# A change to a kernel

A Trainium2 kernel in Tile. Each change is traced through the code before it is run; then its result is given, and at the end why.

## The inputs

From the reference program:

~~~python
D_MODEL = 1024
BATCH = 1
SEQ = 2048
DEPTH = 1
N_META = 16
HEAD_DIM = 64
N_HEADS = D_MODEL // HEAD_DIM
N_KV_HEADS = N_HEADS // 4
GQA_GROUP = N_HEADS // N_KV_HEADS
WINDOW = 128
ATTN_BLOCK = 128
ROPE_THETA = 500000.0
ROPE_DIM = HEAD_DIM // 4
ML_HEADS = 4
ML_V_DIM = D_MODEL // ML_HEADS
ML_QK_DIM = ML_V_DIM // 2
ML_CHUNK = 64
CONV_WIDTH = 4
RMS_EPS = 1e-6
LN_EPS = 1e-6
NEG_BIG = -1e30
ATTN_WIDTH = N_HEADS * HEAD_DIM
KV_WIDTH = N_KV_HEADS * HEAD_DIM
ML_QK_WIDTH = ML_HEADS * ML_QK_DIM
ML_WIDTH = ML_HEADS * ML_V_DIM
SPLIT_SIZES = (ATTN_WIDTH, KV_WIDTH, KV_WIDTH, ATTN_WIDTH,
               2 * ML_QK_WIDTH, ML_WIDTH, ML_HEADS, ML_HEADS, ML_WIDTH, ML_WIDTH,
               D_MODEL, D_MODEL)
IN_WIDTH = sum(SPLIT_SIZES)
SPLIT_POINTS = tuple(int(c) for c in np.cumsum(SPLIT_SIZES)[:-1])
kernel_name = "hybrid_swa_sink_mlstm_gated_merge"
_drawn_inputs = setup_inputs
def setup_inputs(seed: int = 0) -> dict:
    key = jax.random.key(seed)
    ks = jax.random.split(key, 16)
    nrm = jax.random.normal
    x = nrm(ks[0], (BATCH, SEQ, D_MODEL), jnp.float32)
    meta_tokens = nrm(ks[1], (N_META, D_MODEL), jnp.float32)
    norm_pre = 1.0 + 0.01 * nrm(ks[2], (DEPTH, D_MODEL), jnp.float32)
    w_in = nrm(ks[3], (DEPTH, D_MODEL, IN_WIDTH), jnp.float32) * D_MODEL ** -0.5
    attn_sinks = 0.5 * nrm(ks[4], (DEPTH, N_HEADS), jnp.float32)
    conv_w = nrm(ks[5], (DEPTH, CONV_WIDTH, 2 * ML_QK_WIDTH), jnp.float32) * CONV_WIDTH ** -0.5
    conv_b = 0.01 * nrm(ks[6], (DEPTH, 2 * ML_QK_WIDTH), jnp.float32)
    i_bias = 0.1 * nrm(ks[7], (DEPTH, ML_HEADS), jnp.float32)
    f_bias = 3.0 + 3.0 * jax.random.uniform(ks[8], (DEPTH, ML_HEADS), jnp.float32)
    mlstm_gate_bias = jnp.concatenate([i_bias, f_bias], axis=-1)
    mlstm_head_norm = 1.0 + 0.01 * nrm(ks[9], (DEPTH, ML_WIDTH), jnp.float32)
    w_attn_out = nrm(ks[10], (DEPTH, ATTN_WIDTH, D_MODEL), jnp.float32) * ATTN_WIDTH ** -0.5
    w_mlstm_out = nrm(ks[11], (DEPTH, ML_WIDTH, D_MODEL), jnp.float32) * ML_WIDTH ** -0.5
    w_out = nrm(ks[12], (DEPTH, D_MODEL, D_MODEL), jnp.float32) * D_MODEL ** -0.5
    norm_post = 1.0 + 0.01 * nrm(ks[13], (DEPTH, D_MODEL), jnp.float32)
    return {"x": x, "meta_tokens": meta_tokens, "norm_pre": norm_pre, "w_in": w_in,
            "attn_sinks": attn_sinks, "conv_w": conv_w, "conv_b": conv_b,
            "mlstm_gate_bias": mlstm_gate_bias, "mlstm_head_norm": mlstm_head_norm,
            "w_attn_out": w_attn_out, "w_mlstm_out": w_mlstm_out, "w_out": w_out,
            "norm_post": norm_post}
def setup_inputs(seed=0):
    import zlib
    import numpy as np
    out = dict(_drawn_inputs(seed))
    spreads = {}
    factors = {'norm_pre': 3.849,
     'attn_sinks': 64.0,
     'conv_b': 64.0,
     'mlstm_head_norm': 51.111,
     'norm_post': 43.069}
    for name, (base, spread) in spreads.items():
        noise = np.random.default_rng([zlib.crc32(name.encode()), seed]).standard_normal(out[name].shape)
        drawn = base * np.exp(spread * noise) if base else spread * noise
        out[name] = __import__('jax').numpy.asarray(drawn.astype(out[name].dtype))
    for name, factor in factors.items():
        out[name] = (out[name] * factor).astype(out[name].dtype)
    return out
~~~

## The kernel

This version passes the check below. Parts that the changes do not touch are left out, as marked.

~~~python
from contextlib import ExitStack
import numpy as np
import concourse.bass as bass
import concourse.tile as tile
from concourse import mybir
from concourse._compat import with_exitstack
F32 = mybir.dt.float32
R = mybir.dt.float32r
BF = mybir.dt.bfloat16
I32 = mybir.dt.int32
AF = mybir.ActivationFunctionType
ALU = mybir.AluOpType
PSUM = bass.MemoryType.PSUM
DRAM = bass.MemoryType.DRAM
D = 1024
SEQ = 2048
NM = 16
KT = D // 128
NB = SEQ // 128
SB = 512
NH = 16
NG = 4
HD = 64
MH = 4
MV = 256
VW = MV + 2
EPS = 1e-6
HALF_BLOCKS = 8
# ... lines 29 to 32 left out
SBH = HALF_BLOCKS * 128 // SB
# ... lines 34 to 38 left out
SPLIT_LEAD = 2
C_Q, C_K, C_V, C_AZ, C_MQK, C_MV, C_I, C_F, C_O, C_MZ, C_GA, C_GM = (
# ... lines 41 to 43 left out
def _plan():
# ... lines 45 to 52 left out
    def fblock(tiles):
        plan.append(("F", tiles, sum((ft[t] for t in tiles), [])))
    def tg(g):
        cols = _r(C_Q + 256 * g, 256) + _r(C_K + 64 * g, 64) + _r(C_V + 64 * g, 64)
        if g == 0:
            cols += _r(C_I, 8)
        plan.append(("A", g, cols))
    def th(h):
# ... lines 61 to 77 stand in the diff
    tt, stt, ts = V.tensor_tensor, V.scalar_tensor_tensor, V.tensor_scalar
    def pool(name, bufs=1, space=None, es=ctx):
        kw = {} if space is None else {"space": space}
# ... lines 81 to 95 stand in the diff
    G.memset(mh_t, -0.5)
    ones_t = ctile("ones", [128, 128])
    V.memset(ones_t, 1.0)
    S.activation(ctile("act0", [128, 1]), ones_t[:, 0:1], AF.Square)
    def raw_loads(tiles, t0):
        for k in range(KT):
            nc.sync.dma_start(out=tiles[k], in_=xT[k, :, t0:t0 + SB])
    gpre_t = ctile("gpre", [128, KT])
    ident_t = ctile("ident", [128, 128])
    sink_t = ctile("sinks", [128, NH])
    negs_t = ctile("negs", [128, NH])
    cw_t = ctile("cw", [128, KT, 4])
    cb_t = ctile("cb", [128, KT])
    gb_t = ctile("gb", [128, 8])
    hn_t = ctile("hn", [128, KT])
# ... lines 111 to 114 left out
        for t, src in ((ident_t, ident), (rope_t, rope)):
            nc.sync.dma_start(out=t, in_=src)
    def late_consts():
        for t, src in ((sink_t, negs.partition_broadcast(128)), (bm_t, bmask), (sel_t, sel),
                       (gb_t, gbias.partition_broadcast(128)), (cw_t, cw), (cb_t, cb), (hn_t, hnorm)):
            nc.sync.dma_start(out=t, in_=src)
        ts(negs_t, sink_t, -1.0, None, ALU.mult)
    um_t = ctile("um", [128, 128])
    G.affine_select(um_t, ones_t, pattern=[[1, 128]], compare_op=ALU.is_gt, fill=0.0, base=0, channel_multiplier=-1)
    um_t = um_t.bitcast(I32)
    big_t = ctile("big", [128, 1])
    G.memset(big_t, BIG)
# ... lines 127 to 142 stand in the diff
            seq[0] += 1
# ... lines 144 to 152 stand in the diff
            his.append(hi)
            los.append(lo)
            if first:
                each(k, 1)
        return his, los
# ... lines 158 to 164 left out
    kcar = [ctile(f"kcar{g}", [128, 2, 128], R) for g in range(NG)]
    vcar = [ctile(f"vcar{g}", [128, 2, HD], R) for g in range(NG)]
    mcar = ctile("mcar", [1, MH])
    V.memset(mcar, 0.0)
# ... lines 169 to 175 stand in the diff
            kw = {} if bufs is None else {"bufs": bufs}
            return wk.tile(shape, dt, name=name, **kw)
        def meta_tokens():
            mss = wt("mss", [128, 2], bufs=1)
            for i in range(2):
                xs = stage.tile([128, SB], F32, name="xs")
# ... lines 182 to 190 left out
            mps = ps_p.tile([128, SB], F32, name="pj")
# ... lines 192 to 195 left out
        def meta_proj(wh, wl, c0, n, dst):
            ps = ps_a.tile([128, SB], F32, name="acc")
            i = 0
            for k in range(KT):
                for w in (wh[k], wl[k]):
                    T.matmul(ps[0:48, :n], lhsT=um[:, k, :], rhs=w[:, c0:c0 + n],
                             start=(i == 0), stop=(i == 2 * KT - 1))
                    i += 1
            tmp = stage.tile([128, SB], F32, name="xs")
            S.copy(tmp[:NM, :n], ps[32:32 + NM, :n])
            tt(dst, ps[0:NM, :n], tmp[:NM, :n], ALU.add)
        def apply_rope(view, pos, nh, p):
            c = rope_t[:p, pos:pos + 1, 0:16].broadcast_to([p, nh, 16])
            sn = rope_t[:p, pos:pos + 1, 16:24].broadcast_to([p, nh, 8])
            sp = rope_t[:p, pos:pos + 1, 24:32].broadcast_to([p, nh, 8])
            a = wt("ropa", [128, 6, 16], bufs=1)
            b = wt("ropb", [128, 6, 16], bufs=1)
            G.tensor_tensor(a[:p, :nh], view[:, :, 0:16], c, ALU.mult)
            G.tensor_tensor(b[:p, :nh, 0:8], view[:, :, 8:16], sn, ALU.mult)
            G.tensor_tensor(b[:p, :nh, 8:16], view[:, :, 0:8], sp, ALU.mult)
# ... lines 216 to 221 stand in the diff
        def slot():
            clock[0] += 1
            if queue and clock[0] >= clock[1] and clock[0] % SLOTS == CHAIN_PHASE:
                spawn(queue.pop(0))
                clock[1] = clock[0] + ATT_SLOTS
            for ch in list(active):
                if ch[0] <= clock[0]:
                    try:
                        ch[0] = clock[0] + next(ch[1])
                    except StopIteration:
                        active.remove(ch)
        def drain(all_=False):
            while queue or (all_ and active):
                slot()
        GTs = [None] * NHALF
        def gates(c, gt_raw, nb):
            n = nb * 4
            bi = gb_t[:, 0:4].rearrange("p (a h) -> p a h", a=1).broadcast_to([128, nb, 4])
            bf_ = gb_t[:, 4:8].rearrange("p (a h) -> p a h", a=1).broadcast_to([128, nb, 4])
            def gtile(nm):
# ... lines 242 to 248 stand in the diff
            tt(e, e, ff, ALU.min)
            S.activation(e, e, AF.Exp)
            ts(d, e, 2.0, None, ALU.add)
            V.reciprocal(d, d)
            tt(w, e, d, ALU.mult)
            tt(w2_, w, w, ALU.mult)
# ... lines 255 to 264 left out
            sc = stage.tile([128, SB], F32, name="xs")
            lr = sc[:n, 0:256]
            V.tensor_copy(lr, tr[:n, 0:256])
            X = stage.tile([128, SB], F32, name="xs").rearrange("p (a t) -> p a t", a=4)[:n]
# ... lines 269 to 274 left out
            t2 = ps_t.tile([128, SB], F32, name="tr")
# ... lines 276 to 286 left out
            t2 = ps_t.tile([128, SB], F32, name="tr")
# ... lines 288 to 300 left out
            t3 = ps_t.tile([128, SB], F32, name="tr")
# ... lines 302 to 314 left out
            kv = stage.tile([128, SB], F32, name="xs")[:NM, 0:200]
# ... lines 316 to 328 left out
        def attn_front(g, b, ps, rs=None):
            def put(dst, src):
                if rs is None:
                    S.copy(dst, src)
                else:
                    S.activation(dst, src, AF.Copy, scale=rs)
            qkv = wt("qkv", [128, 384], bufs=8)
            put(qkv[:, 0:320], ps[:, 0:320])
# ... lines 337 to 343 stand in the diff
            stt(vt[:, 1], ps[:, 320:384], 1.0 if rs is None else rs, f(vt)[:, 0], ALU.mult, ALU.subtract)
            return attn_block(g, b, qkv, vt, vp, last)
        def attn_block(g, b, qkv, vt, vp, last):
            tr = ps_t.tile([128, SB], F32, name="tr")
            for i in range(3):
                T.transpose(out=tr[:, 128 * i:128 * i + 128], in_=qkv[:, 128 * i:128 * i + 128], identity=ident_t)
# ... lines 350 to 359 left out
            if b > 0:
                src = f(kcar[g]) if b % HALF_BLOCKS == 0 else f(kring[0])[:, :, 144:272]
# ... lines 362 to 366 left out
            P = wt("P", [128, 4, 144], bufs=1)
            mn = wt("mn", [128, 16])
            c0 = 0 if b > 0 else 128
            for pr in range(2):
# ... lines 371 to 383 left out
                for pa in range(2):
                    S.activation(P[:, 2 * pa + pr], sp[:, pa, 128:272], AF.Exp, bias=mn[:, 2 * pr + pa:2 * pr + pa + 1],
                                 scale=-1.0, accum_out=mn[:, 4 + 2 * pr + pa:5 + 2 * pr + pa])
# ... lines 387 to 403 left out
            pc = wt("pc", [128, 2, 4, 128], R, bufs=1)
# ... lines 405 to 407 left out
            if b > 0:
                pp = wt("pp", [128, 2, 4, 128], R, bufs=1)
# ... lines 410 to 426 left out
            for i, (l, r) in enumerate(ops):
                T.matmul(acc, lhsT=l, rhs=r.rearrange("p s q -> p (s q)"), start=(i == 0), stop=(i == len(ops) - 1))
            bs = stage.tile([128, SB], F32, name="xs")[0:64]
            S.copy(bs, acc[64:128])
            ao = wt("ao", [128, 2, 128], bufs=1)
            aov = ao.rearrange("p a q -> p (a q)")
# ... lines 433 to 438 stand in the diff
            th = stage.tile([128, SB], F32, name="xs")
            S.activation(th[:, :n], acc[:, :n], AF.Tanh, scale=0.5)
            stt(dst, th[:, :n], 1.0, acc[:, :n], ALU.add, ALU.mult)
        def conv_sb(kind, h, ps, dst):
            tix = h if kind == "q" else 4 + h
            raw = wt("raw", [128, SB + 3], bufs=1)
            G.tensor_copy(raw[:, 0:3], halo[tix])
            S.copy(raw[:, 3:], ps)
            acc = stage.tile([128, SB], F32, name="xs")
            S.activation(acc, ps, AF.Identity, bias=cb_t[:, tix:tix + 1], scale=cw_t[:, tix, 3:4])
            G.tensor_copy(halo[tix], raw[:, SB:SB + 3])
            conv_silu(acc, raw, dst, tix, SB)
# ... lines 451 to 457 stand in the diff
            G.memset(raw, 0.0)
            for i in range(2):
                T.transpose(out=tr[:, 32 * i:32 * i + NM], in_=qk[:, 128 * i:128 * i + 128],
                            identity=ident_t[:NM, :NM])
                V.tensor_copy(raw[:, i, 3:], tr[:, 32 * i:32 * i + NM])
                V.tensor_copy(halo[4 * i + h], raw[:, i, NM:NM + 3])
            acc = wt("caccm", [128, NM], bufs=1)
            S.activation(acc, raw[:, 1, 3:], AF.Identity, bias=cb_t[:, 4 + h:5 + h], scale=cw_t[:, 4 + h, 3:4])
            km = wt("kTm", [128, NM], bufs=1)
            conv_silu(acc, raw[:, 1], km, 4 + h, NM)
            kmeta[0] = km
        def mlstm_meta(h, wh, wl, GT):
            v1 = stage.tile([128, SB], F32, name="xs")[:NM, 0:MV + 1]
# ... lines 471 to 475 left out
            kw = stage.tile([128, SB], F32, name="xs")[:NM, 0:128]
# ... lines 477 to 492 left out
        def mlstm_block(h, b, j, ps, qT, kT, GT, mrep):
            v1 = wt("v1", [128, 2, VW], R, bufs=3)
# ... lines 495 to 501 left out
        def mlstm_chain(h, b, j, v1, tho, qT, kT, GT, mrep):
# ... lines 503 to 519 left out
            dws = wt("dws", [128, 2, 2, 128], R)
# ... lines 521 to 543 left out
            th = ps_t.tile([128, SB], F32, name="tr")
# ... lines 545 to 549 left out
        def token_scales(c, s):
            ss = wt("ss", [128, 2, 4])
            r0 = c * HALF_BLOCKS * 128 + s * SB
            rs = wt("rs", [128, 2, 4], bufs=4)
            rsn[s] = rs
            for i in range(4):
                for j in range(2):
                    xs = stage.tile([128, SB], F32, name="xs")
# ... lines 558 to 562 left out
        def raw_first():
            tiles = [wt("P", [128, 4, 144], bufs=1).rearrange("p s q -> p (s q)")]
            tiles += [wt("pmb", [128, 4, 128], bufs=1).rearrange("p s q -> p (s q)")]
            tiles += [wt("v1", [128, 2, VW], bufs=3).rearrange("p a n -> p (a n)") for _ in range(3)]
            tiles += [wt("qs", [128, 2, 2, 128], bufs=1).rearrange("p a b q -> p (a b q)")]
            tiles += [wt("dws", [128, 2, 2, 128]).rearrange("p a b q -> p (a b q)") for _ in range(2)]
            return [t[:, 0:SB] for t in tiles]
        ssum = [None]
        def unscaled(s, k):
            src = raw_x[s][k]
            un = units.tile([128, 2, SB], R, name="un")
# ... lines 574 to 576 left out
                sq = stage.tile([128, SB], F32, name="xs")
# ... lines 578 to 586 left out
        def first_scales():
            ps = ps_a.tile([128, SB], F32, name="acc")
            for i in range(4):
                T.matmul(ps[:, i:i + 1], lhsT=ssum[0][:, 128 * i:128 * i + 128], rhs=ones_t[:, 0:1],
                         start=True, stop=True)
            rs = wt("rs", [128, 2, 4], bufs=4)
# ... lines 593 to 609 stand in the diff
                            in_=rs[:, 1, i:i + 1].broadcast_to([128, 128]), identity=ident_t)
            us = []
            yield us
            for k in range(KT):
                if k in (3, 6):
# ... lines 615 to 620 stand in the diff
                else:
                    S.copy(un[:, 0], xs)
                (G if k in pool else V).tensor_tensor(un[:, 1], xs, f(un)[:, 0], ALU.subtract)
                us.append(un)
        def token_proj(us, o, wh, wl, w, ps=None):
            if ps is None:
                ps = ps_p.tile([128, SB], F32, name="pj")
# ... lines 628 to 636 left out
        def feat_proj(us, i, wh, wl):
            ps = ps_p.tile([128, SB], F32, name="pj")
            n = 0
            for k in range(KT):
                for a, ww in ((0, wh), (1, wh), (0, wl)):
# ... lines 642 to 644 left out
                    if n % SLOT == 0 and n < 3 * KT:
                        slot()
            return ps
        def evict_f(nm, ix, ps, c, s, qT, kT):
            if nm in "qk":
                conv_sb(nm, ix, ps, (qT if nm == "q" else kT)[:, s * SB:(s + 1) * SB])
                return
# ... lines 652 to 665 stand in the diff
            banks += [two[:, 0], two[:, 1]]
            for m in range(4 * KT):
                k, i = divmod(m, 4)
                if m == 23:
                    first_scales()
                for n, (a, ww) in enumerate(((0, wh), (0, wl), (1, wh))):
# ... lines 672 to 674 left out
        for c in range(NHALF):
            b0 = c * HALF_BLOCKS
            nb = HALF_BLOCKS + (1 if c == 0 else 0)
            gt_raw = wt("gtr", [128, HALF_BLOCKS + 1, 8], bufs=1)
            if c == 0:
                G.memset(gt_raw[:, 0, 0:4], -BIG)
                G.memset(gt_raw[:, 0, 4:8], BIG)
# ... lines 682 to 689 stand in the diff
                        T.matmul(warm[:, 0:128], lhsT=ones_t, rhs=ones_t, start=True, stop=True)
                    raw_x = [raw_first(), None]
                    u[0] = [None] * KT
                    def each(k, ph):
                        if ph == 0:
                            nc.sync.dma_start(out=raw_x[0][k], in_=xT[k, :, 0:SB])
                            if k == 0:
# ... lines 697 to 713 stand in the diff
                                mt = meta_tokens()
                                next(mt)
                                u[1] = [unscaled(1, k) for k in range(KT)]
                                for _ in token_scales(0, 1):
# ... lines 718 to 726 left out
                            rs = rsn[i // 4][:, 1, i % 4:i % 4 + 1]
                        else:
                            ps = token_proj(u[i // 4], (i % 4) * 128, wh, wl, w)
                        with (tc.high_priority(offset=60) if rs is not None else ExitStack()):
                            chains.append(attn_front(arg, b0 + i, ps, rs))
                            if arg == 0 and rs is not None:
                                S.activation(gt_raw[:, i + nb - HALF_BLOCKS, :], ps[:, 384:392], AF.Copy, scale=rs)
                            elif arg == 0:
                                V.tensor_copy(gt_raw[:, i + nb - HALF_BLOCKS, :], ps[:, 384:392])
                        if c == 0 and i == 6:
                            start(attn_meta(arg, wh, wl, gt_raw))
# ... lines 738 to 748 stand in the diff
                                late = None
                        elif late is not None:
                            r_ = next(late, None)
                            if u[1] is None:
                                u[1] = r_
                                next(late)
                            if i == 3:
                                late = None
                    if c == 0:
                        clock[1] = max(clock[1], clock[0] + 4)
# ... lines 759 to 764 stand in the diff
                    for i in range(HALF_BLOCKS):
                        mrep = max_rows(c, i + nb - HALF_BLOCKS, arg)
                        ps = token_proj(u[i // 4], (i % 4) * 128, wh, wl, w)
                        if c == 0 and i == 0:
                            start(mlstm_meta(arg, wh, wl, GTs[c]))
                        if c > 0 and i == 0:
                            split_state(arg)
# ... lines 772 to 791 stand in the diff
                            t0 = (c + 1) * HALF_BLOCKS * 128
                            if n == 0:
# ... lines 794 to 892 stand in the diff
    a = {k: np.asarray(v) for k, v in inputs.items()}
    x = a["x"][0]
    w_in = a["w_in"][0]
    r = {}
    r["x"] = x
    r["xT"] = x.T.reshape(KT, 128, SEQ)
    r["mx"] = a["meta_tokens"]
# ... lines 900 to 907 stand in the diff
    r["gbias"] = a["mlstm_gate_bias"][0]
    r["hnorm"] = a["mlstm_head_norm"][0].reshape(KT, 128).T
    r["gpost"] = a["norm_post"][0]
    inv = np.float32(500000.0) ** (-np.arange(0, 16, 2, dtype=np.float32) / np.float32(16))
    ang = np.arange(NM + SEQ, dtype=np.float32)[:, None] * inv[None, :].astype(np.float32)
    cos, sin = np.cos(ang), np.sin(ang)
# ... lines 914 to 923 left out
def kernel(**inputs):
# ... lines 925 to 928 left out
    for name, a in _layout(inputs).items():
        arrays[f"in_{name}"] = a
        args.append(nc.dram_tensor(f"in_{name}", a.shape, mybir.dt.from_np(a.dtype), kind="ExternalInput").ap())
    args.append(nc.dram_tensor("out_0_dram", (SEQ, D), F32, kind="ExternalOutput").ap())
# ... lines 933 to 936 left out
~~~

## The check

Each version is built for the chip and then run in the instruction-level simulator with its race detector on. The run must end, and the outputs must be finite and agree with the reference within bounds. A version can fail by a data race, a semaphore race, a deadlock, NaN or inf, wrong values, a read of memory that it has not written, or a refusal by the build. The simulator fills memory that was never written with NaN and refuses most reads of bytes that still belong to an earlier tile. Tile gives a tile its slot at its first write; tiles of one tag take their slots in the order in which the code first writes them, while other ready work may be reordered; a deadlock over slots is found when the kernel is built.

## Change 1, to the kernel above

~~~diff
--- before.py
+++ after.py
@@ -61,17 +61,15 @@
         plan.append(("M", h, _r(C_MV + MV * h, MV) + _r(C_O + MV * h, MV)))
     for i in range(4):
         tg(i)
-        fblock([("ga", i), ("q", i), ("k", i), ("ga", i + 4)])
+        fblock([("q", i), ("k", i)])
         th(i)
-        if i < 3:
-            fblock([("az", 2 * i), ("az", 2 * i + 1), ("mz", 2 * i), ("mz", 2 * i + 1)])
-    fblock([("az", 6), ("az", 7), ("mz", 6), ("mz", 7)])
-    fblock([("gm", i) for i in range(4)])
-    fblock([("gm", i) for i in range(4, 8)])
+        if i % 2:
+            fblock([("ga", 2 * i - 2 + j) for j in range(4)])
     return plan
 PLAN = _plan()
+MATS = ("az", "mz", "gm", "att", "hm", "out")
 @with_exitstack
-def hybrid_layer(ctx: ExitStack, tc: tile.TileContext, x, xT, mx, mxT, gpre, w_all, w2, negs, cw, cb,
+def hybrid_layer(ctx: ExitStack, tc: tile.TileContext, x, xT, mx, mxT, gpre, w_all, wq, negs, cw, cb,
                  gbias, hnorm, gpost, rope, ident, sel, bmask, out):
     nc = tc.nc
     V, S, G, T = nc.vector, nc.scalar, nc.gpsimd, nc.tensor
@@ -81,15 +79,17 @@
         return es.enter_context(tc.tile_pool(name=name, bufs=bufs, **kw))
     const = pool("const")
     dram = pool("dram", 1, DRAM)
-    units = pool("units", 16)
-    wp = pool("wp", 9)
-    stage = pool("stage", 4)
-    ps_p = pool("ps_p", 2, PSUM)
-    ps_s = pool("ps_s", 1, PSUM)
-    ps_t = pool("ps_t", 2, PSUM)
-    ps_a = pool("ps_a", 2, PSUM)
+    es1 = ExitStack()
+    mconst = pool("mconst", 1, None, es1)
+    units = pool("units", 16, None, es1)
+    wp = pool("wp", 9, None, es1)
+    stage = pool("stage", 4, None, es1)
+    ps_p = pool("ps_p", 2, PSUM, es1)
+    ps_s = pool("ps_s", 1, PSUM, es1)
+    ps_t = pool("ps_t", 2, PSUM, es1)
+    ps_a = pool("ps_a", 2, PSUM, es1)
     def ctile(name, shape, dt=F32):
-        return const.tile(shape, dt, name=name)
+        return (const if name in ("mhalf", "hn") else mconst).tile(shape, dt, name=name)
     def f(t):
         return t.bitcast(F32)
     mh_t = ctile("mhalf", [128, HALF_BLOCKS + 1])
@@ -127,16 +127,60 @@
     mr_d = dram.tile([NHALF, 4 * (HALF_BLOCKS + 1), 128], F32, name="mr_d")
     att_d = dram.tile([KT, 128, SEQ], F32, name="att_d")
     hm_d = dram.tile([KT, 128, SEQ], F32, name="hm_d")
-    gate_d = {n: dram.tile([KT, 128, SEQ], F32, name=f"{n}_d") for n in ("az", "mz", "ga", "gm")}
+    part_d = dram.tile([KT, 128, SEQ], F32, name="part_d")
+    uo_d = [[dram.tile([128, 4, SB], F32, name=f"uo{c}{i}_d") for i in range(8)] for c in range(SEQ // (2 * SB))]
+    gate_d = {n: dram.tile([KT, 128, SEQ], F32, name=f"{n}_d") for n in ("ga", "gm")}
+    sw_d = [[dram.tile([128, 4 * SB], F32, name=f"sw{m}{i}_d") for i in range(4)] for m in range(len(MATS))]
+    op_d = {(n, c): [dram.tile([128, 4, SB], F32, name=f"op_{n}{c}{i}_d") for i in range(7)]
+            for n in ("att", "hm", "mg") for c in range(SEQ // (2 * SB))}
+    def token_sums(c):
+        b00, b10, t2, t1, t3, b11, t4, n01 = uo_d[c]
+        def add(dst, src):
+            G.dma_start(out=dst, in_=src, accum_op=ALU.add)
+        add(t1, n01)
+        add(t3, n01)
+        add(t2, b00)
+        yield
+        add(t2, n01)
+        yield
+        add(t4, t2)
+        yield
+    def weight_sums():
+        for a in range(0, len(MATS), 2):
+            pair = (a, a + 1)
+            def cp(dst, src):
+                nc.sync.dma_start(out=dst, in_=src)
+            def add(dst, src):
+                G.dma_start(out=dst, in_=src, accum_op=ALU.add, max_dma_last_dim=4096)
+            for m in pair:
+                cp(sw_d[m][2], wq[m, 0, 0])
+                cp(sw_d[m][0], wq[m, 1, 1])
+            yield
+            for m in pair:
+                add(sw_d[m][2], wq[m, 0, 1])
+                add(sw_d[m][0], wq[m, 0, 1])
+            yield
+            for m in pair:
+                cp(sw_d[m][1], sw_d[m][2])
+            yield
+            for m in pair:
+                add(sw_d[m][1], wq[m, 1, 1])
+            yield
+            for m in pair:
+                cp(sw_d[m][3], sw_d[m][1])
+            yield
+            for m in pair:
+                add(sw_d[m][3], wq[m, 1, 0])
+            yield
     seq = [0]
     extra = [None]
-    def load_w(src, off, w, p2=None, each=None, lead=SPLIT_LEAD):
+    def load_w(src, off, w, each=None, lead=SPLIT_LEAD):
         his, los = [], []
         first = each is not None
         for k in range(KT):
             if first:
                 each(k, 0)
-            if p2 is None and seq[0] % 5 >= 3:
+            if seq[0] % 5 >= 3:
                 raw = extra[0].tile([128, SB], F32, name="wraw2")
             else:
                 raw = wp.tile([128, SB], F32, name="wraw", bufs=3)
@@ -144,9 +188,8 @@
             with (ExitStack() if first else tc.high_priority(offset=DMA_LEAD)):
                 nc.sync.dma_start(out=raw[:, :w],
                               in_=src[off + k * 128 * w:off + (k + 1) * 128 * w].rearrange("(p n) -> p n", n=w))
-            own = p2 is not None and k < 2
-            hi = p2.tile([128, SB], R, name="whi2", bufs=4) if own else wp.tile([128, SB], R, name="whi")
-            lo = p2.tile([128, SB], R, name="wlo2", bufs=4) if own else wp.tile([128, SB], R, name="wlo")
+            hi = wp.tile([128, SB], R, name="whi")
+            lo = wp.tile([128, SB], R, name="wlo")
             with (ExitStack() if first else tc.high_priority(offset=lead)):
                 S.copy(hi[:, :w], raw[:, :w])
                 tt(lo[:, :w], raw[:, :w], f(hi)[:, :w], ALU.subtract)
@@ -169,7 +212,7 @@
     um = ctile("umeta", [128, KT, 48], R)
     G.memset(f(um), 0.0)
     ctx.enter_context(tc.manual_schedule(engines={mybir.EngineType.PE}))
-    with ExitStack() as es1:
+    with es1:
         wk = pool("wk", 2, None, es1)
         extra[0] = wk
         def wt(name, shape, dt=F32, bufs=None):
@@ -216,6 +259,8 @@
             G.tensor_tensor(view[:, :, 0:16], a[:p, :nh], b[:p, :nh], ALU.add)
         active = []
         queue = []
+        done = [0]
+        total = 0
         clock = [0, 0]
         def spawn(gen, delay=0):
             active.append([clock[0] + delay, gen])
@@ -242,7 +287,8 @@
                 return wt(nm, [128, 36], bufs=1)[:, :n]
             def v3(t):
                 return t.rearrange("p (a h) -> p a h", h=4)
-            li, ff, e, d, w, w2_, p_ = (gtile(x) for x in ("g_li", "g_f", "g_e", "g_d", "g_w", "g_w2", "g_p"))
+            li, ff, e, d, w, p_ = (gtile(x) for x in ("g_li", "g_f", "g_e", "g_d", "g_w", "g_p"))
+            w2_ = e
             tt(v3(li), gt_raw[:, :nb, 0:4], bi, ALU.add)
             tt(v3(ff), gt_raw[:, :nb, 4:8], bf_, ALU.add)
             ts(e, ff, -1.0, None, ALU.mult)
@@ -337,7 +383,7 @@
             put(qkv[:, 320:384], ps[:, 256:320])
             apply_rope(qkv.rearrange("p (h d) -> p h d", d=64), b, 6, 128)
             last = b % HALF_BLOCKS == HALF_BLOCKS - 1
-            vt = vcar[g] if last and b < NB - 1 else wt("vt", [128, 2, HD], R, bufs=8)
+            vt = vcar[g] if last and b < NB - 1 else wt("vt", [128, 2, HD], R, bufs=10)
             vp = vcar[g] if b % HALF_BLOCKS == 0 else vring[0]
             vring[0] = vt
             put(vt[:, 0], ps[:, 320:384])
@@ -433,6 +479,7 @@
             tt(aov[0:64], acc[0:64, 0:256], bs[0:64, 0:256], ALU.add)
             tt(aov[64:128], acc[0:64, 256:512], bs[0:64, 256:512], ALU.add)
             nc.sync.dma_start(out=att_d[2 * g:2 * g + 2, :, b * 128:b * 128 + 128].rearrange("a p t -> p a t"), in_=ao)
+            done[0] += 1
         def conv_silu(acc, raw, dst, tix, n):
             for i in range(3):
                 stt(acc[:, :n], raw[:, i:i + n], cw_t[:, tix, i:i + 1], acc[:, :n], ALU.mult, ALU.add)
@@ -451,7 +498,7 @@
         kmeta = [None]
         def conv_meta(h, wh, wl):
             qk = stage.tile([128, SB], F32, name="xs")[:NM, 0:256]
-            meta_proj(wh, wl, 128, 256, qk)
+            meta_proj(wh, wl, 0, 256, qk)
             yield 4
             tr = ps_t.tile([128, SB], F32, name="tr")
             raw = wt("rawm", [128, 2, NM + 3], bufs=1)
@@ -593,17 +640,21 @@
             ts(rs[:, 0], ps[:, 0:4], 1.0 / D, EPS, ALU.mult, ALU.add)
             G.tensor_tensor(rs[:, 1], rs[:, 0], mh_t[:, 0:4], ALU.pow)
             rsn[0] = rs
-        def raw_tiles(t0):
+        def raw_tiles(t0, first=False):
             tiles = []
             for n in ("qT", "kT"):
                 t = wt(n, [128, HALF_BLOCKS * 128], bufs=1)
                 tiles += [t[:, 0:SB], t[:, SB:2 * SB]]
-            for n in ("pc", "pp"):
-                t = wt(n, [128, 2, 4, 128], bufs=1).rearrange("p a s q -> p a (s q)")
-                tiles += [t[:, 0], t[:, 1]]
+            if first:
+                for n in ("pc", "pp"):
+                    t = wt(n, [128, 2, 4, 128], bufs=1).rearrange("p a s q -> p a (s q)")
+                    tiles += [t[:, 0], t[:, 1]]
+            else:
+                tiles += [wt("v1", [128, 2, VW], bufs=3).rearrange("p a n -> p (a n)")[:, 0:SB] for _ in range(3)]
+                tiles += [wt("dws", [128, 2, 2, 128]).rearrange("p a b q -> p (a b q)")]
             raw_loads(tiles, t0)
             return tiles
-        def tokens(raw, rs, pool=(), dve=()):
+        def tokens(raw, rs, t0, pool=(), dve=()):
             pr = ps_a.tile([128, SB], F32, name="acc")
             for i in range(4):
                 T.transpose(out=pr[:, 128 * i:128 * i + 128],
@@ -615,6 +666,13 @@
                     yield
                 xs = raw[k]
                 stt(xs, xs, gpre_t[:, k:k + 1], pr, ALU.mult, ALU.mult)
+                c_, s_ = divmod(t0 // SB, 2)
+                for i in ((0, 3), (5, 4, 2))[s_] if s_ == k // 4 else (() if s_ else (1,)):
+                    nc.sync.dma_start(out=uo_d[c_][i][:, k % 4], in_=xs)
+                if s_ != k // 4:
+                    neg = stage.tile([128, SB], F32, name="xs")
+                    S.activation(neg, xs, AF.Copy, scale=-1.0)
+                    nc.sync.dma_start(out=uo_d[c_][7 if s_ else 6][:, k % 4], in_=neg)
                 un = units.tile([128, 2, SB], R, name="un")
                 if k in dve:
                     V.tensor_copy(un[:, 0], xs)
@@ -652,14 +710,13 @@
             t0 = c * HALF_BLOCKS * 128 + s * SB
             th = stage.tile([128, SB], F32, name="xs")
             S.activation(th, ps, AF.Tanh, scale=0.5)
-            if nm in ("az", "mz"):
-                stt(th, th, 1.0, ps, ALU.add, ALU.mult)
             nc.sync.dma_start(out=gate_d[nm][ix, :, t0:t0 + SB], in_=th)
         def start(gen):
             spawn(gen, next(gen))
         rsn = [None] * SBH
         u = [None, None]
         late = None
+        sums = weight_sums()
         def first_proj(us, wh, wl, w):
             banks = [ps_p.tile([128, SB], F32, name="pj") for _ in range(2)]
             two = ps_s.tile([128, 2, SB], F32, name="s")
@@ -682,8 +739,12 @@
             off = 0
             for pi, (kind, arg, cols) in enumerate(PLAN):
                 w = len(cols)
-                if kind == "A":
-                    drain()
+                if c or pi > 1:
+                    next(sums, None)
+                if pi in (4, 6, 8):
+                    if pi == 4:
+                        usums = token_sums(c)
+                    next(usums)
                 if c == 0 and pi == 0:
                     warm = ps_a.tile([128, SB], F32, name="acc")
                     for _ in range(9):
@@ -697,17 +758,19 @@
                                 nc.sync.dma_start(out=gpre_t, in_=gpre)
                         else:
                             u[0][k] = unscaled(0, k)
-                    wh, wl = load_w(w_all, off, w, None, each)
+                    wh, wl = load_w(w_all, off, w, each)
                 else:
                     wh, wl = load_w(w_all, off, w, lead=100 if c == 0 and pi == 1 else SPLIT_LEAD)
                 off += D * w
                 if c == 0 and pi == 0:
-                    raw_x[1] = raw_tiles(SB)
+                    raw_x[1] = raw_tiles(SB, True)
                     early_consts()
                 if kind == "A":
                     chains = []
                     for i in range(HALF_BLOCKS):
                         rs = None
+                        while len(queue) > HALF_BLOCKS - 1 - i or done[0] < total - HALF_BLOCKS + i:
+                            slot()
                         if c == 0 and arg == 0:
                             if i == 0:
                                 first_ps = first_proj(u[0], wh, wl, w)
@@ -738,11 +801,11 @@
                         slot()
                         if c == 0 and arg == 0 and i >= 3:
                             if i == 3:
-                                scaled = tokens(raw_x[0], rsn[0], dve=(0, 2, 4, 6))
+                                scaled = tokens(raw_x[0], rsn[0], 0, dve=(0, 2, 4, 6))
                                 u[0] = next(scaled)
                             next(scaled, None)
                             if i == 7:
-                                late = tokens(raw_x[1], rsn[1], pool=(1, 3, 5, 7))
+                                late = tokens(raw_x[1], rsn[1], SB, pool=(1, 3, 5, 7))
                                 u[1] = next(late)
                                 for _ in late:
                                     pass
@@ -759,6 +822,7 @@
                     if arg == 0:
                         spawn(gates(c, gt_raw, nb))
                     queue.extend(chains)
+                    total += len(chains)
                     if c + 1 < NHALF and arg in (1, 2):
                         spawn(token_scales(c + 1, arg - 1))
                 elif kind == "M":
@@ -772,20 +836,21 @@
                         spawn(mlstm_block(arg, b0 + i, i + nb - HALF_BLOCKS, ps, qT, kT, GTs[c], mrep))
                         slot()
                 else:
-                    if arg[1][0] == "q":
+                    hasq = arg[0][0] == "q"
+                    if hasq:
                         qT = wt("qT", [128, HALF_BLOCKS * 128], bufs=1)
                         kT = wt("kT", [128, HALF_BLOCKS * 128], bufs=1)
                     lastp = pi == len(PLAN) - 1
                     if not lastp and (c > 0 or pi > 1):
-                        order = [(i, s) for i in range(4) for s in range(SBH)]
+                        order = [(i, s) for i in range(len(arg)) for s in range(SBH)]
                     else:
-                        order = [(i, s) for s in range(SBH) for i in range(4)]
+                        order = [(i, s) for s in range(SBH) for i in range(len(arg))]
                     un = []
                     for n, (i, s) in enumerate(order):
                         nm, ix = arg[i]
                         ps = feat_proj(u[s], i, wh, wl)
-                        if c == 0 and n == 0 and arg[1][0] == "q":
-                            start(conv_meta(arg[1][1], wh, wl))
+                        if c == 0 and n == 0 and hasq:
+                            start(conv_meta(arg[0][1], wh, wl))
                         evict_f(nm, ix, ps, c, s, qT, kT)
                         slot()
                         if lastp and c + 1 < NHALF:
@@ -794,99 +859,216 @@
                                 raw = raw_tiles(t0)
                             elif i == 3:
                                 if s + 1 < SBH:
-                                    un = [list(tokens(raw, rsn[s]))[0], None]
+                                    un = [list(tokens(raw, rsn[s], t0))[0], None]
                                     raw = raw_tiles(t0 + SB)
                     if un:
                         u = un
-                        late = tokens(raw, rsn[1])
+                        late = tokens(raw, rsn[1], (c + 1) * HALF_BLOCKS * 128 + SB)
         drain(True)
-    p2 = pool("p2", 2)
-    gpost_t = p2.tile([128, D], F32, name="gpost", bufs=1)
-    nc.sync.dma_start(out=gpost_t, in_=gpost.partition_broadcast(128))
-    def split_unit(src):
-        un = units.tile([128, 2, SB], R, name="un")
-        S.copy(un[:, 0], src)
-        tt(un[:, 1], src, f(un)[:, 0], ALU.subtract)
-        return un
-    for s in range(SEQ // SB):
-        sl = slice(s * SB, (s + 1) * SB)
-        part = [None] * KT
-        mg = [None] * KT
-        for ph, (src, zn, gn) in enumerate(((att_d, "az", "ga"), (hm_d, "mz", "gm"))):
-            us = []
-            with (tc.high_priority(offset=150) if s == 0 and ph == 0 else ExitStack()):
-                for k in range(KT):
-                    early = s == 0 and ph == 0
-                    if early:
-                        a = p2.tile([128, SB], F32, name=f"part{k}", bufs=1)
-                    else:
-                        a = stage.tile([128, SB], F32, name="xs")
-                    nc.sync.dma_start(out=a, in_=src[k, :, sl])
-                    if early:
-                        if k % 2 == 0:
-                            zz = p2.tile([128, D], F32, name="y", bufs=4)
-                        z = zz[:, k % 2 * SB:(k % 2 + 1) * SB]
-                    else:
-                        z = p2.tile([128, SB], F32, name="zl", bufs=3)
-                    nc.sync.dma_start(out=z, in_=gate_d[zn][k, :, sl])
-                    if ph == 0:
-                        tt(a, a, z, ALU.mult)
-                    else:
-                        stt(a, a, hn_t[:, k:k + 1], z, ALU.mult, ALU.mult)
-                    us.append(split_unit(a))
-            for nb_ in range(2):
-                wh, wl = load_w(w2, (2 * ph + nb_) * D * SB, SB, p2)
-                for i in range(4):
-                    j = nb_ * 4 + i
-                    th = p2.tile([128, SB], F32, name="tl", bufs=3)
-                    nc.sync.dma_start(out=th, in_=gate_d[gn][j, :, sl])
-                    ps = ps_p.tile([128, SB], F32, name="pj")
-                    n = 0
-                    for k in range(KT):
-                        for a, ww in ((0, wh), (1, wh), (0, wl)):
-                            T.matmul(ps, lhsT=ww[k][:, 128 * i:128 * i + 128], rhs=us[k][:, a],
-                                     start=(n == 0), stop=(n == 3 * KT - 1))
-                            n += 1
-                    if ph == 0:
-                        part[j] = p2.tile([128, SB], F32, name=f"part{j}", bufs=1)
-                        stt(part[j], th, 1.0, ps, ALU.add, ALU.mult)
-                    else:
-                        stt(th, th, 1.0, ps, ALU.add, ALU.mult)
-                        tt(part[j], part[j], th, ALU.add)
-                        mg[j] = split_unit(part[j])
-        w_o = load_w(w2, 4 * D * SB, SB, p2)
-        ys, sss = [], []
-        for i in range(4):
-            ys.append(p2.tile([128, D], F32, name="y", bufs=4))
-            sss.append(p2.tile([128, 4], F32, name="yss", bufs=4))
-        for nb_ in range(2):
-            wh, wl = w_o if nb_ == 0 else load_w(w2, 5 * D * SB, SB, p2)
-            for i in range(4):
-                ps = ps_p.tile([128, SB], F32, name="pj")
-                n = 0
-                for k in range(KT):
-                    for a, ww in ((0, wh), (0, wl), (1, wh)):
-                        T.matmul(ps, lhsT=mg[k][:, a, 128 * i:128 * i + 128], rhs=ww[k],
-                                 start=(n == 0), stop=(n == 3 * KT - 1))
-                        n += 1
-                y, ss = ys[i], sss[i]
-                jk = p2.tile([128, SB], BF, name="jk2", bufs=1)
-                S.activation(jk, ps, AF.Square, accum_out=ss[:, nb_:nb_ + 1])
-                cs = slice(nb_ * SB, (nb_ + 1) * SB)
-                if nb_ == 0:
-                    tt(y[:, cs], ps, gpost_t[:, cs], ALU.mult)
-                    ts(ss[:, 2:3], ss[:, 0:1], 1.0 / D, 16.0 * EPS, ALU.mult, ALU.add)
-                    continue
-                r0 = s * SB + i * 128
-                xr = p2.tile([128, D], F32, name="xr")
-                nc.sync.dma_start(out=xr, in_=x[r0:r0 + 128, :])
-                ts(ss[:, 2:3], ss[:, 1:2], 1.0 / D, ss[:, 2:3], ALU.mult, ALU.add)
-                G.tensor_tensor(ss[:, 3:4], ss[:, 2:3], mh_t[:, 0:1], ALU.pow)
-                tt(y[:, cs], ps, gpost_t[:, cs], ALU.mult)
+    PRODS = (("P1", 0, "w00", "b00"), ("P2", 1, "w10", "b10"), ("P6", 0, "s2", "t2"), ("P5", 1, "s1", "t1"),
+             ("P7", 0, "s3", "t3"), ("P3", 1, "s4", "b11"), ("P4", 0, "w11", "t4"))
+    NP = len(PRODS)
+    NPAIR = SEQ // (2 * SB)
+    post = pool("post", 1)
+    res = pool("res", 1)
+    ring = pool("ring", 1)
+    ps_1 = pool("ps_1", 4, PSUM)
+    ps_0 = pool("ps_0", 4, PSUM)
+    SETS = [(n, c, ("u", c)) for c in range(NPAIR) for n in ("az", "mz", "gm")]
+    SETS += [(n, c, ("w", n)) for n in ("att", "hm", "out") for c in range(NPAIR)]
+    OPD = {"att": "att", "hm": "hm", "out": "mg"}
+    IDX = {"P1": 0, "P2": 1, "P6": 2, "P5": 3, "P7": 4, "P3": 5, "P4": 6}
+    def split(pl, nm, src, p, sign=1.0, bufs=None):
+        raw = src.pop(0)
+        op = pl.tile([128, 2, 2, SB], R, name=nm, **({} if bufs is None else {"bufs": bufs}))
+        if sign == 1.0:
+            S.copy(op[:, 0], raw)
+            tt(op[:, 1], raw, f(op)[:, 0], ALU.subtract)
+        else:
+            S.activation(op[:, 0], raw, AF.Copy, scale=sign)
+            stt(op[:, 1], raw, sign, f(op)[:, 0], ALU.mult, ALU.subtract)
+        return op
+    def weight_src(n, name):
+        m = MATS.index(n)
+        v = sw_d[m][int(name[1]) - 1] if name[0] == "s" else wq[m, int(name[1]), int(name[2])]
+        return v.rearrange("p (k n) -> p k n", k=4)
+    N = len(SETS) * NP
+    fetched, ready, resident = {}, {}, {}
+    def fetch(n):
+        u, i = divmod(n, NP)
+        nm, c, key = SETS[u]
+        w_src = weight_src(nm, PRODS[i][2])
+        b_src = (uo_d[c] if key[0] == "u" else op_d[OPD[nm], c])[i]
+        srcs = [w_src, b_src] if key[0] == "u" else [b_src, w_src]
+        if u and SETS[u - 1][2] == key:
+            srcs.pop()
+        fetched[n] = []
+        for src in srcs:
+            for p in range(2):
+                raw = ring.tile([128, 2, SB], F32, name="raw", bufs=4)
+                nc.sync.dma_start(out=raw, in_=src[:, 2 * p:2 * p + 2])
+                fetched[n].append(raw)
+    def prep(n):
+        u, i = divmod(n, NP)
+        raws = fetched.pop(n)
+        st = [split(ring, "st", raws, p, bufs=4) for p in range(2)]
+        if raws:
+            sign = -1.0 if SETS[u][2][0] == "u" and PRODS[i][0] == "P6" else 1.0
+            resident[i] = [split(res, f"r{i}{p}", raws, p, sign) for p in range(2)]
+        ready[n] = (st, resident[i])
+    banks = [[None] * 4, [None] * 4]
+    e1, e2, e5 = [None] * 4, [None] * 4, [None] * 4
+    keep, ysum, gpost_t = {}, {}, []
+    def etile():
+        return post.tile([128, SB], F32, name="e", bufs=8)
+    def ld(src):
+        t = post.tile([128, SB], F32, name="ld", bufs=3)
+        nc.sync.dma_start(out=t, in_=src)
+        return t
+    def kept(nh, sh, g):
+        if nh == sh:
+            t = post.tile([128, SB], F32, name="b22" if nh else "b11", bufs=4)
+            keep[nh, g] = t
+        else:
+            t = post.tile([128, SB], F32, name="bt", bufs=2)
+        return t
+    def store(dst, t):
+        nc.sync.dma_start(out=dst, in_=t)
+    def operands(on, c, nh, sh, g, b):
+        d = op_d[on, c]
+        if (nh, sh) == (0, 0):
+            store(d[IDX["P1"]][:, g], b)
+        elif (nh, sh) == (1, 1):
+            store(d[IDX["P3"]][:, g], b)
+        elif (nh, sh) == (0, 1):
+            b11, b22 = keep[0, g], keep[1, g]
+            tt(b11, b11, b, ALU.subtract)
+            store(d[IDX["P5"]][:, g], b11)
+            tt(b, b22, b, ALU.subtract)
+            store(d[IDX["P7"]][:, g], b)
+            stt(b22, b11, -1.0, b22, ALU.mult, ALU.subtract)
+            store(d[IDX["P6"]][:, g], b22)
+        else:
+            store(d[IDX["P2"]][:, g], b)
+            t2 = keep[1, g]
+            stt(t2, t2, -1.0, b, ALU.mult, ALU.subtract)
+            store(d[IDX["P4"]][:, g], t2)
+    def finish_rows(c, sh, i, y):
+        ss = ysum.pop((sh, i))
+        r0 = (2 * c + sh) * SB + i * 128
+        ts(ss[:, 2:3], ss[:, 0:1], 1.0 / D, 16.0 * EPS, ALU.mult, ALU.add)
+        ts(ss[:, 2:3], ss[:, 1:2], 1.0 / D, ss[:, 2:3], ALU.mult, ALU.add)
+        G.tensor_tensor(ss[:, 3:4], ss[:, 2:3], mh_t[:, 0:1], ALU.pow)
+        for nh in range(2):
+            cs = slice(nh * SB, (nh + 1) * SB)
+            xr = ld(x[r0:r0 + 128, cs])
+            stt(y[nh], y[nh], ss[:, 3:4], xr, ALU.mult, ALU.add)
+            store(out[r0:r0 + 128, cs], y[nh])
+    def quarter(nm, c, nh, sh, g, bank, e):
+        j = 4 * nh + g
+        t0 = (2 * c + sh) * SB
+        sl = slice(t0, t0 + SB)
+        if nm == "out":
+            y = kept(nh, sh, g)
+            if (sh, g) not in ysum:
+                ysum[sh, g] = post.tile([128, 4], F32, name="yss", bufs=8)
+            ss = ysum[sh, g]
+            if not gpost_t:
                 for j in range(2):
-                    cs = slice(j * SB, (j + 1) * SB)
-                    stt(y[:, cs], y[:, cs], ss[:, 3:4], xr[:, cs], ALU.mult, ALU.add)
-                    nc.sync.dma_start(out=out[r0:r0 + 128, cs], in_=y[:, cs])
+                    t = post.tile([128, SB], F32, name="th", bufs=2)
+                    nc.sync.dma_start(out=t, in_=gpost[j * SB:(j + 1) * SB].partition_broadcast(128))
+                    gpost_t.append(t)
+                S.activation(gpost_t[1], gpost_t[1], AF.Copy, scale=-1.0)
+            if e is None:
+                S.activation(etile(), bank, AF.Square, accum_out=ss[:, nh:nh + 1])
+                tt(y, bank, gpost_t[nh], ALU.mult)
+            else:
+                tt(y, bank, e, ALU.add)
+                S.activation(e, y, AF.Square, accum_out=ss[:, nh:nh + 1])
+                tt(y, y, gpost_t[nh], ALU.mult)
+            if nh != sh:
+                finish_rows(c, sh, g, [y, keep[1, g]] if nh == 0 else [keep[0, g], y])
+            return
+        if e is not None:
+            tt(e, bank, e, ALU.add)
+        v = bank if e is None else e
+        if nm == "gm":
+            th = post.tile([128, SB], F32, name="th", bufs=2)
+            S.activation(th, v, AF.Tanh, scale=-0.5 if nh else 0.5)
+            store(gate_d["gm"][j, :, sl], th)
+        elif nm in ("az", "mz"):
+            a = ld((att_d if nm == "az" else hm_d)[j, :, sl])
+            th = post.tile([128, SB], F32, name="th", bufs=2)
+            S.activation(th, v, AF.Tanh, scale=0.5)
+            stt(th, th, -1.0 if nh else 1.0, v, ALU.add, ALU.mult)
+            b = kept(nh, sh, g)
+            if nm == "az":
+                tt(b, a, th, ALU.mult)
+            else:
+                stt(b, a, hn_t[:, j:j + 1], th, ALU.mult, ALU.mult)
+            operands("att" if nm == "az" else "hm", c, nh, sh, g, b)
+        elif nm == "att":
+            th = ld(gate_d["ga"][j, :, sl])
+            b = post.tile([128, SB], F32, name="bt", bufs=2)
+            stt(b, th, 1.0, v, ALU.add, ALU.mult)
+            store(part_d[j, :, sl], b)
+        else:
+            th, pt = ld(gate_d["gm"][j, :, sl]), ld(part_d[j, :, sl])
+            b = kept(nh, sh, g)
+            stt(th, th, 1.0, v, ALU.add, ALU.mult)
+            if nh:
+                stt(b, pt, -1.0, th, ALU.mult, ALU.subtract)
+            else:
+                tt(b, pt, th, ALU.add)
+            operands("mg", c, nh, sh, g, b)
+    with tc.high_priority(offset=300):
+        for n in range(2):
+            fetch(n)
+        prep(0)
+    for n in range(N):
+        u, i = divmod(n, NP)
+        nm, c, key = SETS[u]
+        name, bset = PRODS[i][0], (PRODS[i][1] + u) % 2
+        if n + 2 < N:
+            fetch(n + 2)
+        if n + 1 < N:
+            with (tc.high_priority(offset=200) if n == 0 else ExitStack()):
+                prep(n + 1)
+        fresh = name in ("P1", "P2", "P5")
+        if name in ("P1", "P2"):
+            banks[bset] = [(ps_1 if bset else ps_0).tile([128, SB], F32, name="x") for _ in range(4)]
+        st, rs_ = ready.pop(n)
+        ow, ob = (st, rs_) if key[0] == "u" else (rs_, st)
+        order_ = [(p, g, kk) for p in range(2) for g in range(4) for kk in range(2)]
+        if n == N - 1:
+            order_ = [(p, g, kk) for g in range(4) for p in range(2) for kk in range(2)]
+        for p, g, kk in order_:
+            for m, (a, b) in enumerate(((0, 0), (0, 1), (1, 0))):
+                if nm == "out":
+                    l, r = ob[p][:, a, kk, 128 * g:128 * g + 128], ow[p][:, b, kk]
+                else:
+                    l, r = ow[p][:, a, kk, 128 * g:128 * g + 128], ob[p][:, b, kk]
+                T.matmul(banks[bset][g], lhsT=l, rhs=r, start=(fresh and p == 0 and kk == 0 and m == 0),
+                         stop=(p == 1 and kk == 1 and m == 2), skip_group_check=True)
+        for g in range(4):
+            bk = banks[bset][g]
+            if name == "P1":
+                e1[g] = etile()
+                S.copy(e1[g], bk)
+            elif name == "P2":
+                quarter(nm, c, 0, 0, g, bk, e1[g])
+            elif name == "P6":
+                e2[g] = etile()
+                S.copy(e2[g], bk)
+            elif name == "P5":
+                e5[g] = etile()
+                S.copy(e5[g], bk)
+            elif name == "P7":
+                quarter(nm, c, 1, 1, g, bk, e5[g])
+            elif name == "P3":
+                quarter(nm, c, 0, 1, g, bk, e2[g])
+            else:
+                quarter(nm, c, 1, 0, g, bk, None)
 def _pack(w, cols):
     return np.ascontiguousarray(w[:, cols]).reshape(-1)
 def _layout(inputs):
@@ -900,8 +1082,8 @@
     r["mxT"] = a["meta_tokens"].T.reshape(KT, 128, NM).transpose(1, 0, 2)
     r["gpre"] = a["norm_pre"][0].reshape(KT, 128).T
     r["w_all"] = np.concatenate([_pack(w_in, cols) for _, _, cols in PLAN])
-    r["w2"] = np.concatenate([_pack(a[n][0], slice(i * SB, (i + 1) * SB))
-                              for n in ("w_attn_out", "w_mlstm_out", "w_out") for i in range(2)])
+    mats = [w_in[:, c:c + D] for c in (C_AZ, C_MZ, C_GM)] + [a[n][0] for n in ("w_attn_out", "w_mlstm_out", "w_out")]
+    r["wq"] = np.stack([m.reshape(2, 4, 128, 2, SB).transpose(0, 3, 2, 1, 4).reshape(2, 2, 128, 4 * SB) for m in mats])
     r["negs"] = a["attn_sinks"][0]
     r["cw"] = a["conv_w"][0].T.reshape(KT, 128, 4).transpose(1, 0, 2)
     r["cb"] = a["conv_b"][0].reshape(KT, 128).T
~~~

### Trace

**Step 1, the hunks.**
- Plan: F blocks hold `q, k` only. `ga` follows i=1 and i=3. `az`, `mz` and `gm` leave. `w2` becomes `wq`.
- Pools: most enter `es1`. `mhalf` and `hn` stay in `const`.
- New DRAM tiles `part_d`, `uo_d`, `sw_d`, `op_d`, with accumulating DMAs.
- `load_w` loses `p2`. `g_w2` aliases `g_e`. `vt` goes from 8 to 10 slots. `done`/`total` counters replace `drain()`. `meta_proj` offset goes 128 to 0.
- `raw_tiles` swaps `pc`/`pp` for `v1`/`dws` after the first use. `tokens` stores operands to `uo_d`.
- The second phase becomes seven products per 2x2 block, in pools `post`, `res`, `ring`, `ps_1`, `ps_0`.

**Step 2, plan indices.** The order is A0 F M A1 F M ga A2 F M A3 F M ga, 14 entries. `2 * i - 2 + j` gives ga 0..3 and 4..7. The last entry has four tiles, so `elif i == 3` is still reached. `q` is the first column group, so `meta_proj(wh, wl, 0, 256, qk)` reads q and k. `arg[0][1]` is the head.

**Step 3, weight sums.** `wq[m, kh, nh]` comes from `transpose(0, 3, 2, 1, 4)`. Then s3 = w00+w01, s1 = w11+w01, s2 = s3+w11, s4 = s2+w10. Six advances per pair times three pairs is 18. `next(sums, None)` runs 12 times in c=0 and 14 in c=1, so all sums are written before phase two. Each dependent addition targets a tracked DRAM tile, and the Trainium skill's DMA page demands a completion wait between accumulates; Tile's dependency on the same tile supplies it.

**Step 4, token sums.** Half s=0, k<4 stores b00 to entries 0 and 3. With s=0, k≥4, b10 goes to 1 and -b10 to 6. With s=1, k≥4, b11 goes to 5, 4 and 2. With s=1, k<4, -b01 goes to 7. Adds give t1 = b00-b01, t3 = b11-b01, t2 = b11+b00-b01, t4 = t2-b10. The three `next(usums)` at pi 4, 6 and 8 run all additions. For c=1 the second half comes from `late`, consumed in A0 by i=3, earlier than pi 4. Every entry is written first.

**Step 5, is the algebra right?** Negate output half nh=1. Winograd's form then wants P1 = w00·b00, P2 = w10·b10, P6 = -s2·t2, P5 = s1·(b00-b01), P7 = s3·t3, P3 = s4·b11, P4 added as w11·t4. The code has all of these. The P6 sign comes from `sign = -1.0` for u keys; for operands from `op_d`, `stt(b22, b11, -1.0, b22, ALU.mult, ALU.subtract)` gives -t2 already, and `t2*-1 - b` gives t4. The split with sign -1 yields -raw minus hi, correct.

**Step 6, PSUM accumulation.** For u=0, bank set 0 takes P1 (start), P6, P7, P4. Set 1 takes P2 (start), P5 (start), P3. C(0,0) = P2+e1. e2 = P1+P6. C(1,1) = P1+P6+P7+e5 with e5 = P5. C(0,1) = P5+P3+e2. C(1,0) = set 0 after P4. All four agree. For u=1 the sets swap by `(PRODS[i][1] + u) % 2`, and P1 and P2 reallocate four tiles each. Each bank holds one group. `start` is true only at p=0, kk=0, m=0, per g. By the Trainium skill's PSUM page, engine reads leave the bits, so P6 without start adds. ScalarE copies against later matmuls are ordered by the tile dependency. 4+4 banks is 8, after `es1` has released the earlier eight.

**Step 7, signs at eviction.** For nh=1: `gm` uses scale -0.5. `az` computes (tanh(v/2)-1)·v with v=-z, giving (1+tanh)z. `att` stores a negated part, and `hm` forms -pt-th. `out` uses `gpost_t[1]` scaled by -1. `finish_rows` pairs (0,1) with `keep[1,g]`, and `keep[0,g]` with (1,0). Values stand.

**Step 8, operand written before fetch?** `op_d["mg", 0]` is written in u=8 (n 56..62) and fetched from n=68. `att` operands come from u=0 and 3 and are fetched from n=40. `hm` operands come from u=1 and 4. `part_d` comes from u=6,7 and is read in 8,9. In code order each write comes first.

**Step 9, slots in phase two.** `raw` has 4 slots; fetch(1) needs those that prep(0) frees, and prep(0) depends only on fetch(0), so there is no cycle. `st` holds n and n+1. `res` is rewritten when the key changes, after product i of the previous set has been issued. `e` holds at most e2 and e5, eight tiles. `gpost_t` takes both `th` slots, but no `th` is requested after the first `out`. `yss` has 8 for (sh, g).

**Step 10, phase-two bytes.** `res` 14×8192 = 114688. `raw` 16384, `st` 32768. `post`: 23 tiles of 2048 = 47104. The sum is 210944. `yss`, even padded to 128 B, adds 1024, and `mhalf` with `hn` 256: 212224. The limit is about 208 KiB (about 212800). It fits, narrowly.

**Step 11, attention overlap.** At A(g+1), trip i, the loop forces `done >= total - 8 + i`. By the loop's other bound, on `len(queue)`, `qkv` then has at most 7-i old plus i+1 new, within 8. `vt` for c=1, group 3: the old group can hold 9-i, the new i+1, so 10. This equals the new bound. For the first A0, total is 0 and the condition is false. `done` rises at the end of each block and `slot()` spawns from the queue, so the loop ends.

**Step 12, does the last F block lock up?** `raw_tiles` at n=0 takes `qT`/`kT` right after M3, when chains may still be unemitted. The loads wait for release of the old `qT`. PE runs in code order; its first use of the new units is A0 of c=1. Eight `feat_proj` calls, each with slots, lie between, so the chains' PE work should come first. The chains' exact yields and `SLOT` are left out. `v1` and `dws` readers end in `tokens`, for the same reason. No cycle appears in printed lines.

**Step 13, aliasing in `gates`.** `tt(w2_, w, w, ALU.mult)` overwrites `e` after `w` is formed. Lines 255 to 264 are left out; no printed line reads `e` later. For log1p via e/(2+e), w alone suffices.

**Step 14, lifetimes of constants.** Phase two uses `mh_t` and `hn_t`, both in `const`. `ident`, `gpre` and the carries are used only inside `es1`. Operands are legal: GpSimd touches SBUF or DRAM only, and each VectorE instruction has at most one PSUM input.

**Step 15, weighing.** No fault is established. The riskiest new access is the reuse of `qT` by `raw_tiles` straight after M3, closed by its first PE consumer standing in the next A0. Next are the narrow space total and the unseen reads of `e`. The forecast is a pass.

Verdict before the run: it passes the check (chance of passing: 80 in 100).

### Result

The version read memory that it had not written, or went out of bounds.

~~~text
RuntimeError: Attempt to read data for sbuf tensor halo0_205 (id: 34) accessed memory that's uninitialized
~~~

## Trying a fix

The message names `halo0`, likely the carry tile `halo[0]` of q for head 0, read before any write. `conv_sb` reads it in `G.tensor_copy(raw[:, 0:3], halo[tix])`; in the first half the write that should come first is `V.tensor_copy(halo[4 * i + h], raw[:, i, NM:NM + 3])` in `conv_meta`, after `yield 4`. `start` runs that generator only up to the yield, and `evict_f` follows with no slot between. The old block began with `("ga", i)`, so a gate was evicted there and the writes came during later slots. The line `fblock([("q", i), ("k", i)])` puts q at n == 0, for every head, and k soon after. A repair must emit both halo writes before the first q eviction. Exhausting `conv_meta` at its call does so without relying on a slot count.

~~~diff
--- before.py
+++ after.py
@@ -851,5 +851,6 @@
                         ps = feat_proj(u[s], i, wh, wl)
                         if c == 0 and n == 0 and hasq:
-                            start(conv_meta(arg[0][1], wh, wl))
+                            for _ in conv_meta(arg[0][1], wh, wl):
+                                pass
                         evict_f(nm, ix, ps, c, s, qT, kT)
                         slot()
~~~

Both halo writes of a head now stand before its first `conv_sb`, for all four heads, and the tile dependency orders the copies. No tile is added. The transposes come earlier in the PE order, so `tr` and `rawm` meet other live chains, a small deadlock risk. The failing version was already built, which speaks against a slot cycle elsewhere. Later work, such as the partial sums and the seven products, may still hide a wrong value or race. Chance of passing: 77 in 100.

The patched version passed the check.

The run confirms that emitting both `halo` writes before the first q eviction removes the fault; the patched version was not run on a chip. The try's "must" is stricter than the rule for k: that write need only stand before the first k eviction, and it comes along because one loop makes both. It cures the order for q of all four heads. It gives up the four slots of other work between the meta projection and its transposes. Starting `conv_meta` before `feat_proj` could keep some overlap, but would rest on `SLOT`, which is left out.

## Why change 1 failed

The deciding rule comes from the code and the message: Tile follows traced order, so in unrolled code, as here, a read emitted before its write is not ordered after it. Before the change the leading gate tile, which reads no halo, kept the two apart. A chip would be harmed (not run): the convolution takes stale bytes, and the late write replaces the tail that `conv_sb` saved, likely before the next 512-token tile reads it.

The trace in hindsight. No step visited the order of `start(conv_meta(...))` and `evict_f`. Step 2 came closest: "`q` is the first column group, so `meta_proj(wh, wl, 0, 256, qk)` reads q and k." It checked the column offset and took for granted that moving `q` to the front changed nothing else. Running trip n=0 by hand would have shown it, since all the lines involved were printed, with the sole printed writes of `halo` in `conv_meta` and in `conv_sb` after its own read. Step 1 listed the new plan without asking what the leading `ga` tile had kept apart.

Step 15 is therefore false where it says that no fault is established and where it forecasts a pass. The space sum in step 10 recounts to 212224 against about 212800, and the 18 advances and 14 plan entries also stand. The reuse of `qT` that step 15 ranked riskiest is unchanged in the patched version.

To carry over. When a change reorders or removes work in a loop that steps generators by slots, run the first trip and count the slots between a generator's start and the first reader of what it writes after its yield.
